# A change to a kernel

A Trainium2 kernel in raw Bass. Each change is traced through the code before it is run; then its result is given, and at the end why.

## The inputs

From the reference program:

~~~python
D_MODEL = 1024
BATCH = 1
SEQ = 512
DEPTH = 1
GRID_W = 64
CTX_LEN = 256
M_HEADS = 8
M_QK_DIM = 64
M_V_DIM = 128
M_QK = M_HEADS * M_QK_DIM
M_V = M_HEADS * M_V_DIM
M_CHUNK = 64
H_HEADS = 8
H_K_DIM = 128
H_V_DIM = 128
H_K = H_HEADS * H_K_DIM
H_V = H_HEADS * H_V_DIM
H_CHUNK = 16
FFN_HIDDEN = 2816
N_MOD = 9
EPS = 1e-6
PROJ_SIZES = (M_QK, M_QK, M_V, M_V, 2 * M_HEADS, 2 * M_HEADS,
              H_K, 2 * H_K, H_V, H_V, D_MODEL, D_MODEL)
ATTN_HEADS = 8
KV_HEADS = 2
HEAD_DIM = 64
Q_PER_KV = ATTN_HEADS // KV_HEADS
ATTN_WIDTH = ATTN_HEADS * HEAD_DIM
KV_WIDTH = KV_HEADS * HEAD_DIM
SSM_WIDTH = D_MODEL - ATTN_WIDTH
SSM_GROUP = 16
SSM_GROUPS = SSM_WIDTH // SSM_GROUP
SSM_STATE = 64
CMP_BLOCK = 32
CMP_STRIDE = 16
CMP_HIDDEN = 256
SEL_BLOCK = 64
SEL_TOPN = 16
WINDOW = 512
Q_BLOCK = 128
FORCE_SCORE = 1.0e4
ROPE_THETA = 10000.0
FFN_DIM = 2816
CONV_WIDTH = 3
NORM_EPS = 1e-6
IN_WIDTH = ATTN_WIDTH + 6 * KV_WIDTH + 3 * ATTN_HEADS + SSM_WIDTH
def setup_inputs(seed=0):
    out = dict(first_inputs(seed))
    for name, value in second_inputs(seed + 1).items():
        if name != "x":
            out[name + "_2"] = value
    return out
def setup_inputs(seed=0):
    import zlib
    import numpy as np
    out = dict(_drawn_inputs(seed))
    spreads = {}
    factors = {'lam_re_2': 200.0,
     'lam_im_2': 32.24,
     'log_step_2': 38.008,
     'b_re_2': 36.68,
     'b_im_2': 38.072,
     'c_re_2': 37.624,
     'c_im_2': 37.152}
    for name, (base, spread) in spreads.items():
        noise = np.random.default_rng([zlib.crc32(name.encode()), seed]).standard_normal(out[name].shape)
        drawn = base * np.exp(spread * noise) if base else spread * noise
        out[name] = jnp.asarray(drawn.astype(out[name].dtype))
    for name, factor in factors.items():
        out[name] = (out[name] * factor).astype(out[name].dtype)
    return out
~~~

## The kernel

This version passes the check below. Parts that the changes do not touch are left out, as marked.

~~~python
import math
from contextlib import ExitStack
import numpy as np
import concourse.bass as bass
from concourse import mybir
F32 = mybir.dt.float32
FR = mybir.dt.float32r
U8 = mybir.dt.uint8
ALU = mybir.AluOpType
ACT = mybir.ActivationFunctionType
AX = mybir.AxisListType
D = 1024
KT = 8
TL = 512
TC = 256
# ... lines 16 to 19 left out
GR1 = (4, 4, 4, 4, 4, 2)
# ... lines 21 to 58 left out
CH = 8
NC = TL // CH
def shape_constants():
# ... lines 62 to 74 left out
    half = 32
# ... lines 76 to 186 left out
    vec = {
        "cc": np.stack([f["c"][0].reshape(8, 128).T, f["c_ctx"].reshape(8, 128).T], 2).reshape(128, 16),
        "c2": cols(f["c_2"][0]),
        "ada_b": cols(f["ada_b"][0]), "ada2_b": cols(f["b_ada_2"][0]),
        "g_ffn1": cols(f["ffn1_norm"][0]), "g_mix": cols(f["mix_norm"][0]),
        "g_ffn2": cols(f["ffn2_norm"][0]), "g_fin": cols(f["final_norm"]),
# ... lines 193 to 215 left out
    def of(self, *event):
        self.n += self.by
        if self.value.setdefault(event, self.n) != self.n:
            raise ValueError(f"{event} happens twice")
        return self.sem, self.by
    def at(self, *event):
        return self, self.value.get(event, 0)
# ... lines 223 to 230 left out
    def wait_ge(self, signal, value):
        if self.counting:
            return
        if value <= 0:
            raise ValueError(f"no such event of {signal.value}")
        if self.met.get(id(signal), 0) < value:
            self.met[id(signal)] = value
            self.e.wait_ge(signal.sem, value)
class Ring:
    def __init__(self, bufs):
        self.bufs, self.of = list(bufs), {}
# ... lines 242 to 244 left out
    def take(self, w, *key):
        i, events = self.free.pop(0)
        for signal, *event in events:
            w.wait_ge(*signal.at(*event))
        self.of[key] = i
        return self.bufs[i]
    def give(self, key, *events):
        self.free.append((self.of[key], events))
    def __call__(self, *key):
        return self.bufs[self.of.get(key, 0)]
def mm(e, out, l, r, st, sp):
    return e.matmul(out, l, r, start=st, stop=sp)
# ... lines 257 to 271 left out
def build(nc, dr, out_dram, ctx):
    signals, rings = [], []
    def sig(name, by=1):
        signals.append(Signal(ctx.enter_context(nc.semaphore(name)), by))
# ... lines 276 to 296 left out
    def rows(ap, k):
        return ap.rearrange("p (k t) -> p k t", k=k)
# ... lines 299 to 303 left out
    X = al("x", KT * TL)
    xv = rows(X, KT)
# ... lines 306 to 314 left out
    YT = al("yt", 512)
    base = len(held)
    def vec(n):
        o, c = VOFF[n]
        return VECS[:, o:o + c]
# ... lines 320 to 327 left out
    modv = mod.rearrange("p (f c) -> p f c", c=2)
# ... lines 329 to 331 left out
    h1l, h1c, h2l = [sm(8) for _ in range(3)]
# ... lines 333 to 339 left out
    def m1(i, c=0):
        return modv[:, 8 * i:8 * i + 8, c]
    def m2(i):
        return mod2[:, 8 * i:8 * i + 8]
    XC = al("xc", KT * TC)
    xcv = rows(XC, KT)
# ... lines 346 to 356 left out
    HALF = (TL + TC) // 2
    FORMS = ("P1", "P2", "P3", "P5", "P7", "P6", "P4")
    NF = 4 * HALF
    FXH = al("fh", 7 * NF, FR)
    FXL = al("fl", 7 * NF, FR)
    back_to(len(held) - 1)
    FXF = al("ff", 7 * NF)
    def form(z, P):
        o = NF * FORMS.index(P)
        return z[:, o:o + NF]
# ... lines 367 to 370 left out
    f1_hid = pair("h", max(GR1), TL + TC)
    NOP = 7
    OPH = [al("oh", 512, FR) for _ in range(5)]
    OPL = [al("ol", 512, FR) for _ in range(5)]
# ... lines 375 to 381 left out
    T_W = YT[:, 0:HALF]
    masks = CSTS[:, COFF["rmF"][0]:NCST]
    T_U = [masks[:, HALF * i:HALF * i + HALF] for i in range(2)]
    T_V = masks[:, 2 * HALF:3 * HALF]
# ... lines 386 to 446 left out
    DN = [sm(2) for _ in range(2)]
# ... lines 448 to 472 left out
    A1 = al("a1", 1024)
# ... lines 474 to 547 left out
    banks = ring([p[:, :] for p in PS])
# ... lines 549 to 552 left out
    setup = sig("setup")
# ... lines 554 to 557 left out
    mvV = sig("mv_dve")
# ... lines 559 to 561 left out
    siluA, gateV, gateP = sig("ffn_silu"), sig("ffn_gate"), sig("ffn_gate_pool")
    hidA, hidP = sig("ffn_hid_hi"), sig("ffn_hid_lo")
# ... lines 564 to 566 left out
    def weight(key):
# ... lines 568 to 595 left out
    def act_square(e, w, name, src, T, k, sq, gain=1.0):
# ... lines 597 to 677 left out
    def amp(e, w, name, g, sc, dst):
        e.scalar_tensor_tensor(out=dst, in0=sc, scalar=1.0, in1=g, op0=ALU.add, op1=ALU.mult).then_inc(*setup.of(name))
    def half(e, w, name, v, dst):
        e.tensor_scalar(dst, v, 0.5, None, ALU.mult).then_inc(*setup.of(name))
# ... lines 682 to 728 left out
    def dve_start(e, w):
        w.wait_ge(*ld.at("vec"))
        e.memset(eps, EPS).then_inc(*setup.of("eps"))
        e.tensor_tensor(mx, lbl[:, :, 0, :], lbl[:, :, 1, :], ALU.max).then_inc(*setup.of("lb_max"))
        w.wait_ge(*setup.at("lb_max"))
        e.tensor_tensor(e0, lbl[:, :, 0, :], mx, ALU.subtract).then_inc(*setup.of("lb_sub0"))
        e.tensor_tensor(e1, lbl[:, :, 1, :], mx, ALU.subtract).then_inc(*setup.of("lb_sub1"))
        w.wait_ge(*smallA.at("e1"))
        w.wait_ge(*setup.at("lb_sub1"))
        e.tensor_tensor(mx, e0, e1, ALU.add).then_inc(*setup.of("lb_sum"))
        w.wait_ge(*setup.at("lb_sum"))
        e.reciprocal(mx, mx).then_inc(*setup.of("lb_inv"))
        w.wait_ge(*setup.at("lb_inv"))
        e.tensor_tensor(lb, e0, mx, ALU.mult).then_inc(*setup.of("lb"))
        w.wait_ge(*setup.at("lb"))
        e.tensor_scalar(olb, lb, -1.0, 1.0, ALU.mult, ALU.add).then_inc(*setup.of("olb"))
# ... lines 745 to 750 left out
        e.tensor_tensor(modv[:, 0:16, :], banks("rowT")[:, 0:32].rearrange("p (f c) -> p f c", c=2),
                        vec("ada_b")[:, 0:16].unsqueeze(2).to_broadcast([128, 16, 2]), ALU.add).then_inc(*setup.of("mod"))
        w.wait_ge(*setup.at("mod"))
        amp(e, w, "a1l", vec("g_ffn1"), m1(1), a1l)
        amp(e, w, "a1c", vec("g_ffn1"), m1(1, 1), a1c)
    MV = [("adat", u, 2 if u < 20 else 1) for u in range(8, 36)]
    MV_1 = len(MV)
    MV += [("adat2", u, 1) for u in range(24)]
    cbL, cbA = [sig(f"cb{i}", 16) for i in range(2)], sig("cb_act")
    def dve_mv(e, w, n):
        if n >= len(MV):
            return
        name, u, nv = MV[n]
        ap, there = weight((name, u, 2048))
        w.wait_ge(*cbA.at("c2" if n >= MV_1 else "c"))
        w.wait_ge(*there)
        for j in range(2):
            wv = ap[:, 1024 * j:1024 * j + 1024]
            f = 2 * u + j
            for c in range(nv):
                dst = modv[:, f, c:c + 1] if name == "adat" else mod2[:, f:f + 1]
                v = CB2 if name == "adat2" else CB[c]
                if c + 1 < nv and n + j:
# ... lines 774 to 786 stand in the diff
        e.tensor_tensor(modv[:, 24:40, 1], modv[:, 24:40, 1], vec("ada_b")[:, 24:40], ALU.add).then_inc(*setup.of("mod_c"))
        w.wait_ge(*setup.at("mod_c"))
        amp(e, w, "aml", vec("g_mix"), m1(4), aml)
        amp(e, w, "amc", vec("g_mix"), m1(4, 1), amc)
        amp(e, w, "a2l", vec("g_ffn2"), m1(7), a2l)
        half(e, w, "h2l", m1(8), h2l)
    def dve_mv_second(e, w):
        w.wait_ge(*mvV.at(len(MV) - 1, 1, 0))
        e.tensor_tensor(mod2, mod2, vec("ada2_b"), ALU.add).then_inc(*setup.of("mod2"))
        w.wait_ge(*setup.at("mod2"))
# ... lines 797 to 803 left out
    def split_hi(e, w, key, half_):
# ... lines 805 to 807 left out
        e.activation(hi[:, 0:key[2]], ap, ACT.Copy).then_inc(*hiA.of(key))
# ... lines 809 to 813 left out
    def split_hi1(e, w, key, high):
# ... lines 815 to 817 left out
        e.activation(hi[:, 0:key[2]], ap, ACT.Copy).then_inc(*hiA.of(key))
# ... lines 819 to 821 left out
    def split_lo1(e, w, key, high):
        ap, there = weight(key)
        w.wait_ge(*hiA.at(key))
        e.tensor_tensor(below(key), ap, high(key)[:, 0:key[2]].bitcast(F32), ALU.subtract).then_inc(*loV.of(key))
# ... lines 826 to 855 left out
        for i, ((name, src, T, gain, shift, rs, hi, lo), k) in enumerate(norm_seq(parts)):
# ... lines 857 to 865 left out
        for x, name, src, T, sq, gain, free in F.more["then"]:
            dve_square(e, w, name, T, m, sq)
    def pe_then(e, w, F):
        for x, name, src, T, sq, gain, free in F.more["then"]:
# ... lines 870 to 879 left out
            if F.more.get("tables") and F.tiles[i][0] == "in":
# ... lines 881 to 883 left out
    def act_ffn(e, w, F):
        hh_, hl_ = F.hid
        for i, (kind, n, q, j, key) in enumerate(F.tiles):
            if 2 <= i + 1 < len(F.tiles):
                split_hi(e, w, F.tiles[i + 1][4], F.more["half"])
            if F.more.get("tables") and i == 1:
                act_tables(e, w, 0)
                w.wait_ge(*cbL[1].at("c2"))
                e.activation(CB2, CB2, ACT.Silu).then_inc(*cbA.of("c2"))
# ... lines 893 to 902 left out
            for x, (xh, xl, T) in enumerate(F.xs):
                if F.more["gate"] == "swiglu":
                    w.wait_ge(*upP.at(F.name, j, 0, x))
                    s = F.more["sil"].take(w, F.name, j, x)
                    e.activation(s[:, 0:T], banks(F.name, j, 0, x)[:, 0:T], ACT.Silu).then_inc(*siluA.of(F.name, j, x))
# ... lines 908 to 942 left out
        for i, (kind, n, q, j, key) in enumerate(F.tiles):
            if 2 <= i + 1 < len(F.tiles):
                split_lo(e, w, F.tiles[i + 1][4], F.more["half"])
# ... lines 946 to 983 left out
                        e.scalar_tensor_tensor(out=dst[:, m, :], in0=banks(F.name, n, "dn", m, x)[:, o:o + T],
                                               scalar=g[:, m:m + 1], in1=dst[:, m, :], op0=ALU.mult,
                                               op1=ALU.add).then_inc(*accV.of(F.name, n, m, event))
                dve_second_rows(e, w, F, i)
    def pool_ffn(e, w, F):
        hh_, hl_ = F.hid
        for kind, n, q, j, key in F.tiles:
# ... lines 991 to 993 left out
            for x, (xh, xl, T) in enumerate(F.xs):
                if F.more["gate"] == "swiglu":
                    s = F.more["sil"](F.name, j, x)[:, 0:T]
                else:
                    zb, ub = F.more["bufs"]
                    s = ub(j, 0)
                    w.wait_ge(*siluA.at(F.name, j, x))
# ... lines 1001 to 1003 left out
                e.tensor_tensor(hl_[:, q, o:o + T], s, hh_[:, q, o:o + T].bitcast(F32),
                                ALU.subtract).then_inc(*hidP.of(F.name, j, x))
                o += T
    def pe_ffn(e, w, F):
# ... lines 1008 to 1013 left out
        def first_out(n, nk, wh, wl):
# ... lines 1015 to 1018 left out
            for ks in (range(nk - 1), (nk - 1,)):
                for y in range(2):
                    c = slice(128 * y, 128 * y + 128)
                    for x in range(len(F.xs)):
                        o, T = bounds[x]
                        b = banks(F.name, n, "dn", y, x)[:, 0:T]
                        for k in ks:
                            w.wait_ge(*hidP.at(F.name, sum(F.groups[:n]) + k, x))
# ... lines 1027 to 1030 left out
        kind, n, q, j, key = F.tiles[0]
        wh, wl = [rows(p, KT) for p in F.more["half"](key)]
        w.wait_ge(*loV.at(key))
        for x, (xh, xl, T) in enumerate(F.xs):
            for y in range(2):
                banks.take(w, F.name, j, y, x)
            for k in range(KT):
                for norm in F.more["norm"][x]:
                    w.wait_ge(*nlV.at(norm, k))
# ... lines 1040 to 1046 left out
        for i, (kind, n, q, j, key) in enumerate(F.tiles):
# ... lines 1048 to 1055 left out
            for y in range(2):
                c = slice(128 * y, 128 * y + 128)
                o = 0
                for x, (xh, xl, T) in enumerate(F.xs):
# ... lines 1060 to 1066 left out
                    elif kind == "out":
                        name = (F.name, n, "dn", 2 * q + y, x)
                        b = banks.take(w, *name)[:, 0:T]
                        for k in range(nk):
                            w.wait_ge(*hidP.at(F.name, sum(F.groups[:n]) + k, x))
                            m = pe_group3(e, b, wh, wl, c, hh_[:, :, o:o + T], hl_[:, :, o:o + T], k, k == 0, k == nk - 1)
                        m.then_inc(*dnP.of(F.name, n, 2 * q + y, x))
                        banks.give(name, (accV, F.name, n, 2 * q + y, F.more["emptied"][x]))
                    o += T
            if kind == "in" and F.more.get("tables"):
# ... lines 1077 to 1091 stand in the diff
    PARTS1 = [x for t in F1.tiles for x in parts1(t)]
# ... lines 1093 to 1102 stand in the diff
    def place(x):
        return PLACE1[x] % NOP
    def emptied1(w, x):
        i = PLACE1[x] - NOP
# ... lines 1107 to 1113 stand in the diff
        kind, j, P, *_ = x
        if kind == "in":
            if P not in PLAIN:
                return rows(OPF[place(x)], 4)
            k, c = PLAIN[P]
            return rows(weight(("f1i", j, 2048))[0], KT)[:, k:k + 4, c:c + 128]
        g = GR1[j]
        c = x[3]
        return weight(("f1o", 4 * j + P, 256 * g))[0][:, 512 * c:512 * c + 512]
    def here1(w, x):
        kind, j, P, *_ = x
        w.wait_ge(*weight(("f1i", j, 2048) if kind == "in" else ("f1o", 4 * j + P, 256 * GR1[j]))[1])
    def shaped(z, x):
        return rows(z[place(x)], 4) if x[0] == "in" else z[place(x)]
    def act_high1(e, w, x):
        if x[0] == "in" and x[2] not in PLAIN:
            w.wait_ge(*f1V.at("weight sum", x))
        else:
            here1(w, x)
            emptied1(w, x)
        e.activation(shaped(OPH, x), raw1(x), ACT.Copy).then_inc(*f1A.of("weight high", x))
    def dve_low1(e, w, x):
        w.wait_ge(*f1A.at("weight high", x))
        e.tensor_tensor(shaped(OPL, x), raw1(x), shaped(OPH, x).bitcast(F32), ALU.subtract).then_inc(*f1V.of("weight low", x))
    def dve_sum1(e, w, j, P):
        x = ("in", j, P)
        v = rows(weight(("f1i", j, 2048))[0], KT)
        a11, a12, a21, a22 = v[:, 0:4, 0:128], v[:, 4:8, 0:128], v[:, 0:4, 128:256], v[:, 4:8, 128:256]
        here1(w, x)
        emptied1(w, x)
        if P == "P5":
            a, b, op = a21, a22, ALU.add
        elif P == "P6":
            w.wait_ge(*f1V.at("weight sum", ("in", j, "P5")))
            a, b, op = raw1(("in", j, "P5")), a11, ALU.subtract
        elif P == "P3":
            w.wait_ge(*f1V.at("weight sum", ("in", j, "P6")))
            a, b, op = a12, raw1(("in", j, "P6")), ALU.subtract
        else:
            a, b, op = a11, a21, ALU.subtract
        e.tensor_tensor(raw1(x), a, b, op).then_inc(*f1V.of("weight sum", x))
    def sp_ffn1(e, w):
        def get(tile):
            load(e, w, tile[4], (f1V, "weight low", parts1(tile)[-1]))
        get(F1.tiles[0])
        get(F1.tiles[1])
        e.dma_start(CB[0], dr["crow"][:, 0:1024]).then_inc(*cbL[0].of("c"))
        e.dma_start(CB[1], dr["crow"][:, 1024:2048]).then_inc(*cbL[1].of("ctx"))
        for i in range(len(F1.tiles)):
            for c in range(FIRST1[i], FIRST1[i] + UNITS1[i]):
                name, u, nv = MV[c]
                load(e, w, (name, u, 2048), (mvV, c, 1, nv - 1))
# ... lines 1166 to 1172 stand in the diff
    def act_form(e, w, P, src):
        e.activation(form(FXH, P), form(FXF, src), ACT.Copy).then_inc(*f1A.of("form high", P))
    def act_norm1(e, w):
        def full(i):
            (name, src, T, gain, shift, rs), k = x_seq[i]
            y, b = ybuf1[i % 3], shift[:, k:k + 1]
            w.wait_ge(*f1V.at("scaled", name, k))
            if name == "x":
                e.activation(stage(k, 0), y[:, 0:HALF], ACT.Identity, bias=b).then_inc(*f1A.of("filled", "first", k))
# ... lines 1182 to 1218 stand in the diff
            if i >= 3:
                w.wait_ge(*f1A.at("filled", x_seq[i - 3][0][0], x_seq[i - 3][1]))
# ... lines 1221 to 1275 stand in the diff
        q = j - sum(GR1[:n])
        if n:
            w.wait_ge(*dnP.at("f1", n - 1, 7, 1))
        w.wait_ge(*gateV.at("f1", j, half))
        e.activation(hh_[:, q, HALF * half:HALF * half + HALF], T_V if half else T_W, ACT.Copy).then_inc(*hidA.of("f1", j, half))
    def act_ffn1(e, w):
        act_norm1(e, w)
        w.wait_ge(*cbL[0].at("c"))
        w.wait_ge(*cbL[1].at("ctx"))
        for v in CB:
            e.activation(v, v, ACT.Silu).then_inc(*cbA.of("c" if v is CB[1] else "first"))
        for i, (kind, n, q, j, key) in enumerate(F1.tiles):
            after = parts1(F1.tiles[i + 1]) if i + 1 < len(F1.tiles) else []
# ... lines 1289 to 1295 stand in the diff
                    w.wait_ge(*gateV.at("f1", j - 2, 0))
                e.activation(T_U[j % 2], banks("f1", j, "P1")[:, 0:HALF], ACT.Copy).then_inc(*f1A.of("copied", j, "P1"))
                high(*after[1:3])
                w.wait_ge(*f1V.at("combined", j, "C11"))
                e.activation(T_W, T_W, ACT.Silu).then_inc(*siluA.of("f1", j, 0))
                high(*after[3:5])
                w.wait_ge(*f1V.at("combined", j, "C12"))
                e.activation(T_V, T_V, ACT.Silu).then_inc(*siluA.of("f1", j, 1))
                high(*after[5:6])
                act_high_hid(e, w, j, 1)
                high(*after[6:7])
                act_high_hid(e, w, j, 0)
            else:
# ... lines 1309 to 1313 left out
                high(*after)
        for key in HGK[0:2]:
            split_hi1(e, w, key, hg_hi)
        act_then(e, w, F1, 3)
    def dve_ffn1(e, w):
        w.wait_ge(*setup.at("a1c"))
        dve_norm1(e, w)
        for i, (kind, n, q, j, key) in enumerate(F1.tiles):
            after = parts1(F1.tiles[i + 1]) if i + 1 < len(F1.tiles) else []
            sums = bool(after) and after[0][0] == "in"
            u = list(range(FIRST1[i], FIRST1[i] + UNITS1[i]))
# ... lines 1325 to 1332 stand in the diff
                for x in some:
                    dve_low1(e, w, x)
            def added(P):
                if sums:
                    dve_sum1(e, w, after[0][1], P)
# ... lines 1338 to 1343 stand in the diff
                added("P5")
                units(u[1:])
                w.wait_ge(*f1A.at("copied", j, "P1"))
                if j:
                    w.wait_ge(*hidP.at("f1", j - 1, 0))
                joined("P2", "C11", T_W, t_u)
                low(*after[1:2])
                added("P6")
                if sums:
                    low(*after[2:3])
                w.wait_ge(*f1V.at("combined", j, "C11"))
                joined("P6", "U2", t_u, t_u)
                if j:
                    w.wait_ge(*hidA.at("f1", j - 1, 1))
                    w.wait_ge(*hidP.at("f1", j - 1, 1))
                w.wait_ge(*f1V.at("combined", j, "U2"))
# ... lines 1360 to 1362 left out
                w.wait_ge(*f1V.at("combined", j, "V"))
                if j:
                    w.wait_ge(*gateV.at("f1", j - 1, 1))
# ... lines 1366 to 1370 left out
                w.wait_ge(*f1V.at("combined", j, "C22"))
# ... lines 1372 to 1374 left out
                w.wait_ge(*siluA.at("f1", j, 1))
                e.tensor_tensor(T_V, T_V, T_Y, ALU.mult).then_inc(*gateV.of("f1", j, 1))
                if sums:
                    low(*after[5:6])
                w.wait_ge(*f1V.at("combined", j, "U3"))
                joined("P4", "C21", t_u, t_u, ALU.subtract)
                w.wait_ge(*siluA.at("f1", j, 0))
                w.wait_ge(*f1V.at("combined", j, "C21"))
                e.tensor_tensor(T_W, T_W, t_u, ALU.mult).then_inc(*gateV.of("f1", j, 0))
# ... lines 1384 to 1393 left out
            else:
                low(*after)
                units(u[0:1])
            if n == LAST1 and q == 3:
                for key in HGK[0:2]:
                    split_lo1(e, w, key, hg_hi)
            for m in (2 * q, 2 * q + 1):
                if n == LAST1 and q and m < 7:
                    for k in (2 * q - 2, 2 * q - 1) if m % 2 == 0 else ():
                        dve_then(e, w, F1, k)
# ... lines 1404 to 1410 stand in the diff
                    e.scalar_tensor_tensor(out=dst[:, m, :], in0=banks("f1", n, "dn", m, x)[:, o:o + T],
                                           scalar=g[:, m:m + 1], in1=dst[:, m, :], op0=ALU.mult,
                                           op1=ALU.add).then_inc(*accV.of("f1", n, m, event))
            if sums:
                added("P3")
                low(*after[3:7])
            units(u[1:])
    def pool_ffn1(e, w):
        hh_, hl_ = f1_hid
        for kind, n, q, j, key in F1.tiles:
            if kind == "in":
                for half in (1, 0):
                    c = slice(HALF * half, HALF * half + HALF)
                    w.wait_ge(*hidA.at("f1", j, half))
                    e.tensor_tensor(hl_[:, q, c], T_V if half else T_W, hh_[:, q, c].bitcast(F32),
                                    ALU.subtract).then_inc(*hidP.of("f1", j, half))
    def pe_ffn1(e, w):
        hh_, hl_ = f1_hid
        def product(j, P):
            x = ("in", j, P)
            b = banks.take(w, "f1", j, P)
# ... lines 1432 to 1444 stand in the diff
                    if P == "P1":
                        banks.give(("f1", j, P), (f1A, "copied", j, P))
                    else:
                        banks.give(("f1", j, P), (f1V, "combined", j, read[P]))
                continue
            xs = parts1(F1.tiles[i])
            w.wait_ge(*f1V.at("weight low", xs[-1]))
# ... lines 1452 to 1460 stand in the diff
            def done(y, x, m):
                m.then_inc(*dnP.of("f1", n, 2 * q + y, x))
                banks.give(("f1", n, "dn", 2 * q + y, x), (accV, "f1", n, 2 * q + y, F1.more["emptied"][x]))
            four = [(y, x) for y in range(2) for x in range(2)]
            if q == 0:
                for y, x in four:
                    banks.take(w, "f1", n, "dn", y, x)
                for y, x in four:
                    for k in range(j - 1):
                        step(y, x, k)
# ... lines 1471 to 1494 left out
    def act_mix(e, w):
# ... lines 1496 to 1499 left out
        for k in range(KT):
            src, dst = columns(xms, x1h, k)
            w.wait_ge(*nmV.at("mx", k))
            e.activation(dst, src, ACT.Identity, bias=m1(3)[:, k:k + 1]).then_inc(*pmA.of(k))
# ... lines 1504 to 1510 left out
    def dve_mix(e, w):
        w.wait_ge(*end1[0].at(*end1[1:]))
        w.wait_ge(*setup.at("h2l"))
        w.wait_ge(*statA.at("mx", "exp"))
        for k in range(KT + 1):
# ... lines 1516 to 1518 left out
            if k:
                src, hi = columns(xms, x1h, k - 1)
# ... lines 1521 to 1578 left out
    FILL = [("whf", 0, "l", "b0", 0), ("whf", 0, "l", "b0", 1), ("whf", 0, "c", "b0", 2), ("whf", 1, "l", "b1", 0),
# ... lines 1580 to 1673 left out
    def act_hgrn(e, w):
        for item, *a in HG:
            if item == "fill":
                h, p = a
                name, half_, which, dst, part = FILL[p]
# ... lines 1679 to 1872 left out
    def pe_hgrn(e, w):
        def square(o, l, r, c, st=True, sp=True):
            return mm(e, o[:, 128 * c:128 * c + 128], l, r, st, sp)
        def first():
# ... lines 1877 to 1889 left out
        for item, *a in HG:
            if item == "fill":
                h, p = a
                name, half_, which, dst, part = FILL[p]
# ... lines 1894 to 2175 left out
    NTB = [XC[:, 516:774], XC[:, 774:1032]]
# ... lines 2177 to 2239 left out
    def dve_scan(e, w):
        split_lo1(e, w, MGK[0], mg_hi)
        for item, n in ML[2:]:
# ... lines 2243 to 2253 left out
            elif item == "div":
                for hf in range(2):
                    nt, dn = NTB[hf], DN[hf]
# ... lines 2257 to 2548 left out
    def act_tables(e, w, j):
# ... lines 2550 to 2557 left out
        jt, step = tab_step(j)
# ... lines 2559 to 2580 left out
    def dve_tables(e, w, j):
# ... lines 2582 to 2584 left out
        if j == 0:
# ... lines 2586 to 2592 left out
            tt(t1, s5c["ph"].unsqueeze(2).to_broadcast(wide), powers, ALU.mult).then_inc(*tbV.of("phm"))
            tt(t0, s5c["ls"].unsqueeze(2).to_broadcast(wide), powers, ALU.mult).then_inc(*tbV.of("lsm"))
# ... lines 2595 to 2601 left out
        jt, step = tab_step(j)
# ... lines 2603 to 2608 left out
        if step == 0:
            if jt == 0:
# ... lines 2611 to 2613 left out
                tt(p, p, T5[:, 0:288].unsqueeze(1).to_broadcast([128, 4, 288]), ALU.mult).then_inc(*tbV.of("pow"))
# ... lines 2615 to 2632 left out
            full = [128, 8, CH, 16]
# ... lines 2634 to 2643 left out
            tt(A1, A1, T5[:, 0:1024], ALU.add).then_inc(*tbV.of(jt, "A"))
# ... lines 2645 to 2668 left out
    def pe_tables(e, w, j):
        WP, WQ, CA, c, s, mg = s5_table(T5)
        jt, step = tab_step(j)
# ... lines 2672 to 2680 left out
        if step == 2:
            for v in range(2):
                b = banks.take(w, "tk", jt, v)
                w.wait_ge(*tbV.at(jt, "CA"))
                for g in range(4):
                    m = mm(e, b[0:16, 128 * g:128 * g + 128], BM[:, 4 * v + g, :],
                           CA[:, 4 * v + g, 0:CH, :].rearrange("p m c -> p (m c)"), True, True)
                m.then_inc(*tbP.of(jt, "K", v))
                banks.give(("tk", jt, v), (tbA, jt, "K", v))
    nfV, finV = sig("last_norm"), sig("last_norm_sum")
# ... lines 2691 to 2698 stand in the diff
    end2 = (accV, "f2", len(GR2) - 1, 7, 0)
    endN = (nfV, "fin", 7)
    def act_ffn2(e, w):
        w.wait_ge(*statP.at("n2"))
        act_rsqrt(e, w, "n2", banks("n2"), TL, D, f2_tmp[4])
        act_norm3(e, w, f2_parts, f2_tmp[0:3])
        w.wait_ge(*nlV.at("n2", KT - 1))
        act_ffn(e, w, F2)
        w.wait_ge(*statP.at("fin"))
        act_rsqrt(e, w, "fin", banks("fin"), TL, D, f2_tmp[4])
    def dve_ffn2(e, w):
        w.wait_ge(*endG[0].at(*endG[1:]))
        dve_norm3(e, w, f2_parts, f2_tmp[0:3])
        w.wait_ge(*nlV.at("n2", KT - 1))
# ... lines 2713 to 2716 left out
        e.tensor_tensor(f2_tmp[5], banks("b2"), f2_tmp[4], ALU.mult).then_inc(*finV.of("sum"))
        w.wait_ge(*finV.at("sum"))
# ... lines 2719 to 2730 left out
    def sp_b2(e, w):
# ... lines 2732 to 2740 left out
        w.wait_ge(*rpV.at(5, "sum"))
# ... lines 2742 to 2757 left out
    def act_proj(e, w):
        def first_parts(r):
            w.wait_ge(*rpV.at(r, "add"))
            for h in range(2):
                E, hi, lo = stacked(r, h)
                e.activation(hi, roped(r)[1][E, :], ACT.Copy).then_inc(*hqA.of(r, h))
        for r, name in enumerate(ROPE):
# ... lines 2765 to 2767 left out
            if r >= 2:
                w.wait_ge(*rpV.at(r - 2, "sum"))
# ... lines 2770 to 2777 left out
        for i in range(2):
            w.wait_ge(*prP.at("s", i))
            e.activation(rows(us[:, i, :], CH), banks("pr", "s", i).rearrange("p (k t) -> p t k", t=CH), ACT.Copy).then_inc(*usA.of(i))
        b2_half.give((B2K[4],), (prP, "s", 1))
        w.wait_ge(*rpV.at(6, "sum"))
# ... lines 2783 to 2788 left out
        for i in range(2, 4):
            w.wait_ge(*prP.at("s", i))
            e.activation(rows(us[:, i, :], CH), banks("pr", "s", i).rearrange("p (k t) -> p t k", t=CH), ACT.Copy).then_inc(*usA.of(i))
# ... lines 2792 to 2820 left out
                e.tensor_tensor(x1, x1, x2_, ALU.add).then_inc(*rpV.of(r, "add"))
# ... lines 2822 to 2824 left out
                    e.tensor_tensor(lo, x1[E, :], hi.bitcast(F32), ALU.subtract).then_inc(*rpV.of(r, "sum" if h else 0))
# ... lines 2826 to 2957 left out
    AU = [(n // 8, n % 8, 128 * (n // 8 + 1)) for n in range(32)]
# ... lines 2959 to 3150 left out
                    e.tensor_reduce(r, scv, AX.X, ALU.add).then_inc(*cmV.of(n, "sum"))
# ... lines 3152 to 3437 left out
    F3 = Ffn("f3", "f3i", "f3o", GR2, [(*f3_x, TL)], f3_hid, gate="conv", half=f3_half, conv=(cw, vec("conv_b")),
             bufs=(ring(ZB), ring(UB)), into=[(0, 0, TL, xv, m2(5), 0)], emptied=(0,),
             norm=(("n3",),), then=[(0, "out", xv, TL, Q3, None, None)])
# ... lines 3441 to 3551 left out
~~~

## The check

Each version is built for the chip and then run in the instruction-level simulator with its race detector on. The run must end, and the outputs must be finite and agree with the reference within bounds. A version can fail by a data race, a semaphore race, a deadlock, NaN or inf, wrong values, a read of memory that it has not written, or a refusal by the build. The simulator fills memory that was never written with NaN and refuses most reads of bytes that still belong to an earlier tile.

## Change 1, to the kernel above

~~~diff
--- before.py
+++ after.py
@@ -774,13 +774,15 @@
                     w.wait_ge(*(mvV.at(n, 0, 0) if j else mvV.at(n - 1, 1, 0)))
                 e.scalar_tensor_tensor(out=JUNK if c + 1 < nv else wv, in0=wv, scalar=1.0, in1=v, op0=ALU.mult,
                                        op1=ALU.mult, accum_out=dst).then_inc(*mvV.of(n, j, c))
-    def dve_mv_first(e, w):
-        w.wait_ge(*mvV.at(3, 1, 1))
-        e.tensor_tensor(modv[:, 16:24, :], modv[:, 16:24, :],
-                        vec("ada_b")[:, 16:24].unsqueeze(2).to_broadcast([128, 8, 2]), ALU.add).then_inc(*setup.of("mod_1"))
-        w.wait_ge(*setup.at("mod_1"))
-        half(e, w, "h1l", m1(2), h1l)
-        half(e, w, "h1c", m1(2, 1), h1c)
+    def dve_mv_first(e, w, c):
+        f = slice(16 + 2 * c, 18 + 2 * c)
+        m = slice(2 * c, 2 * c + 2)
+        w.wait_ge(*mvV.at(c, 1, 1))
+        e.tensor_tensor(modv[:, f, :], modv[:, f, :], vec("ada_b")[:, f].unsqueeze(2).to_broadcast([128, 2, 2]),
+                        ALU.add).then_inc(*setup.of("mod_1", c))
+        w.wait_ge(*setup.at("mod_1", c))
+        e.tensor_scalar(h1l[:, m], modv[:, f, 0], 0.5, None, ALU.mult).then_inc(*setup.of("h1l", c))
+        e.tensor_scalar(h1c[:, m], modv[:, f, 1], 0.5, None, ALU.mult).then_inc(*setup.of("h1c", c))
     def dve_mv_end(e, w):
         w.wait_ge(*mvV.at(MV_1 - 1, 1, 0))
         e.tensor_tensor(modv[:, 24:72, 0], modv[:, 24:72, 0], vec("ada_b")[:, 24:72], ALU.add).then_inc(*setup.of("mod_l"))
@@ -1077,15 +1079,16 @@
                 pe_tables(e, w, j)
         pe_then(e, w, F)
     F1 = Ffn("f1", "f1i", "f1o", GR1, [(None, None, HALF)] * 2, f1_hid,
-             into=[(0, 0, HALF, xv[:, :, 0:HALF], h1l, "first"), (1, 0, TL - HALF, xv[:, :, HALF:TL], h1l, 0),
-                   (1, TL - HALF, TC, xcv, h1c, 1)],
-             emptied=("first", 1),
+             into=[(0, 0, TL, xv, h1l, 0), (1, 0, TC, xcv, h1c, 1)], emptied=(0, 1),
              then=[(0, "mx", xv, TL, Q1X, None, None), (1, "mc", xcv, TC, Q1C, None, None)])
     end1 = (accV, "f1", len(GR1) - 1, 7, 1)
     LAST1 = len(GR1) - 1
-    PLAIN = {"P1": (0, 0), "P2": (4, 0), "P4": (4, 128)}
+    PLAIN = {"P1": (0, 0), "P2": (4, 0), "P4": (4, 128), "A0": (0, 0), "A1": (4, 0), "U0": (0, 128), "U1": (4, 128)}
+    WHOLE1 = 2
     def order1(j):
-        return ("P1", "P2", "P5", "P6", "P7", "P3", "P4") if j else ("P1", "P2", "P5", "P7", "P3", "P6", "P4")
+        if j < WHOLE1:
+            return ("A0", "U0", "A1", "U1")
+        return ("P1", "P2", "P5", "P6", "P7", "P3", "P4")
     def parts1(tile):
         kind, n, q, j, key = tile
         return [("in", j, P) for P in order1(j)] if kind == "in" else [("out", n, q, c) for c in range((j + 1) // 2)]
@@ -1093,10 +1096,12 @@
     PLACE1 = {x: i for i, x in enumerate(PARTS1)}
     UNITS1 = []
     for kind_, n_, q_, *_r in F1.tiles:
-        if kind_ == "in":
-            UNITS1.append(1)
+        if n_ == 0:
+            UNITS1.append(1 if (kind_, q_) in (("in", 3), ("out", 0), ("out", 1), ("out", 2)) else 0)
+        elif n_ < 3:
+            UNITS1.append(1 if kind_ == "out" else 0)
         else:
-            UNITS1.append(1 if q_ == 1 and n_ < 4 or q_ == 3 and n_ < 2 else 0)
+            UNITS1.append(1 if n_ < LAST1 else 0)
     FIRST1 = [sum(UNITS1[:i]) for i in range(len(UNITS1))]
     assert sum(UNITS1) == MV_1 and max(GR1) == 4
     f1P, f1A, f1V = sig("f1_product"), sig("f1_act"), sig("f1_dve")
@@ -1107,7 +1112,7 @@
         if i >= 0:
             kind, n, q, *_ = PARTS1[i]
             if kind == "in":
-                w.wait_ge(*f1P.at(n, q))
+                w.wait_ge(*f1P.at(n, *((("AU".index(q[0]), 1) if n < WHOLE1 and q[1] == "1" else (q,)))))
             else:
                 w.wait_ge(*dnP.at("f1", n, 2 * q + 1, 1))
     def raw1(x):
@@ -1166,7 +1171,12 @@
             if i + 2 < len(F1.tiles):
                 get(F1.tiles[i + 2])
     x_parts = [("x", xv, TL, a1l, m1(0), RSL), ("c", xcv, TC, a1c, m1(0, 1), RSC)]
-    x_seq = [(part, k) for part in x_parts for k in range(KT)]
+    x_seq = [(part, k) for k in range(KT) for part in x_parts]
+    def normed(z, k, h):
+        if h and k < 4:
+            return f1_hid[z][:, 2 + k // 2, HALF * (k % 2):HALF * (k % 2) + HALF]
+        P = "P3" if h else ("P1", "P2")[k // 4]
+        return rows(form((FXH, FXL)[z], P), 4)[:, k % 4, :]
     def stage(k, h):
         P = (("P5", "P7"), ("P4", "P6"))[k // 4][h]
         return rows(form(FXF, P), 4)[:, k % 4, :]
@@ -1182,37 +1192,28 @@
                 e.activation(stage(k, 1)[:, 0:TL - HALF], y[:, HALF:TL], ACT.Identity, bias=b).then_inc(*f1A.of("filled", name, k))
             else:
                 e.activation(stage(k, 1)[:, TL - HALF:HALF], y[:, 0:TC], ACT.Identity, bias=b).then_inc(*f1A.of("filled", name, k))
-        def high(P):
-            act_high1(e, w, ("in", 0, P))
-        high("P1")
-        for i in range(4):
-            full(i)
-        w.wait_ge(*f1A.at("filled", "first", 3))
-        act_form(e, w, "P1", "P5")
-        for i in range(4, 8):
-            full(i)
-        w.wait_ge(*f1A.at("filled", "first", 7))
-        act_form(e, w, "P2", "P4")
-        high("P2")
-        for i in range(8, 12):
-            full(i)
-        high("P5")
-        for i in range(12, 16):
-            full(i)
-        w.wait_ge(*f1A.at("filled", "c", 7))
-        act_form(e, w, "P3", "P6")
-        w.wait_ge(*f1V.at("form sum", "P5"))
-        act_form(e, w, "P5", "P5")
-        high("P7")
-        w.wait_ge(*f1V.at("form sum", "P7"))
-        act_form(e, w, "P7", "P7")
-        high("P3")
-        high("P6")
-        w.wait_ge(*f1V.at("form sum", "P6"))
-        act_form(e, w, "P6", "P6")
-        high("P4")
-        w.wait_ge(*f1V.at("form sum", "P4"))
-        act_form(e, w, "P4", "P4")
+        def high(j, *some):
+            for P in some:
+                act_high1(e, w, ("in", j, P))
+        high(0, "A0", "U0")
+        for k in range(KT):
+            full(2 * k)
+            full(2 * k + 1)
+            for h, name in ((0, "first"), (1, "c")):
+                w.wait_ge(*f1A.at("filled", name, k))
+                e.activation(normed(0, k, h), stage(k, h), ACT.Copy).then_inc(*f1A.of("normed high", k, h))
+            if k == 1:
+                high(0, "A1", "U1")
+            if k == 6:
+                high(1, "A0", "U0")
+        high(1, "A1", "U1")
+        for P in ("P5", "P7", "P6", "P4"):
+            w.wait_ge(*f1V.at("form sum", P))
+            act_form(e, w, P, P)
+            if P == "P5":
+                high(2, "P1", "P2")
+            if P == "P7":
+                high(2, "P5")
     def dve_norm1(e, w):
         def scaled(i):
             (name, src, T, gain, shift, rs), k = x_seq[i]
@@ -1221,55 +1222,45 @@
             w.wait_ge(*statA.at(name, "exp"))
             e.scalar_tensor_tensor(out=ybuf1[i % 3][:, 0:T], in0=src[:, k, :], scalar=gain[:, k:k + 1], in1=rs[:, 0:T],
                                    op0=ALU.mult, op1=ALU.mult).then_inc(*f1V.of("scaled", name, k))
-        def low(P, src):
+        def normed_low(k):
+            for h in range(2):
+                w.wait_ge(*f1A.at("normed high", k, h))
+                e.tensor_tensor(normed(1, k, h), stage(k, h), normed(0, k, h).bitcast(F32),
+                                ALU.subtract).then_inc(*f1V.of("normed low", k, h))
+        def low(P):
             w.wait_ge(*f1A.at("form high", P))
-            e.tensor_tensor(form(FXL, P), form(FXF, src), form(FXH, P).bitcast(F32), ALU.subtract).then_inc(*f1V.of("form low", P))
+            e.tensor_tensor(form(FXL, P), form(FXF, P), form(FXH, P).bitcast(F32), ALU.subtract).then_inc(*f1V.of("form low", P))
         def diff(P, a, b):
             e.tensor_tensor(form(FXF, P), form(FXF, a), form(FXF, b), ALU.subtract).then_inc(*f1V.of("form sum", P))
-        def weights(P):
-            dve_low1(e, w, ("in", 0, P))
-        for i in range(4):
-            scaled(i)
-        weights("P1")
-        scaled(4)
-        scaled(5)
-        low("P1", "P5")
-        scaled(6)
-        scaled(7)
-        weights("P2")
-        scaled(8)
-        scaled(9)
-        low("P2", "P4")
-        for i in range(10, 14):
-            scaled(i)
-        dve_sum1(e, w, 0, "P5")
-        w.wait_ge(*f1A.at("filled", "c", 3))
-        w.wait_ge(*f1V.at("form low", "P1"))
+        def weights(j, *some):
+            for P in some:
+                dve_low1(e, w, ("in", j, P))
+        for k in range(KT):
+            scaled(2 * k)
+            scaled(2 * k + 1)
+            if k == 0:
+                weights(0, "A0", "U0")
+            else:
+                normed_low(k - 1)
+            if k == 2:
+                weights(0, "A1", "U1")
+        normed_low(KT - 1)
+        weights(1, "A0", "U0", "A1", "U1")
         diff("P5", "P7", "P5")
-        scaled(14)
-        scaled(15)
-        dve_sum1(e, w, 0, "P7")
-        dve_sum1(e, w, 0, "P6")
-        w.wait_ge(*f1A.at("filled", "c", 7))
         diff("P7", "P6", "P7")
-        weights("P5")
-        low("P3", "P6")
-        dve_sum1(e, w, 0, "P3")
         w.wait_ge(*f1V.at("form sum", "P5"))
-        w.wait_ge(*f1V.at("form low", "P3"))
         diff("P6", "P6", "P5")
+        low("P5")
+        weights(2, "P1", "P2")
         w.wait_ge(*f1V.at("form sum", "P6"))
-        low("P5", "P5")
-        weights("P7")
-        w.wait_ge(*f1V.at("form low", "P2"))
         diff("P4", "P6", "P4")
-        low("P7", "P7")
-        weights("P3")
-        weights("P6")
+        dve_sum1(e, w, 2, "P5")
+        dve_sum1(e, w, 2, "P6")
+        weights(2, "P5")
+        low("P7")
         w.wait_ge(*f1V.at("form sum", "P4"))
-        low("P6", "P6")
-        weights("P4")
-        low("P4", "P4")
+        low("P6")
+        low("P4")
     def act_high_hid(e, w, j, half):
         hh_, hl_ = f1_hid
         n = next(i for i in range(len(GR1)) if j < sum(GR1[:i + 1]))
@@ -1289,7 +1280,18 @@
             def high(*some):
                 for x in some:
                     act_high1(e, w, x)
-            if kind == "in":
+            if kind == "in" and j < WHOLE1:
+                for half in range(2):
+                    w.wait_ge(*f1P.at(j, 0, half))
+                    if j:
+                        w.wait_ge(*hidP.at("f1", j - 1, half))
+                    e.activation(T_V if half else T_W, banks("f1", j, 0, half)[:, 0:HALF],
+                                 ACT.Silu).then_inc(*siluA.of("f1", j, half))
+                for half in range(2):
+                    act_high_hid(e, w, j, half)
+                if j == WHOLE1 - 1:
+                    high(*after[3:7])
+            elif kind == "in":
                 high(*after[0:1])
                 w.wait_ge(*f1P.at(j, "P1"))
                 if j >= 2:
@@ -1325,8 +1327,8 @@
             def units(some):
                 for c in some:
                     dve_mv(e, w, c)
-                    if c == 3:
-                        dve_mv_first(e, w)
+                    if c < 4:
+                        dve_mv_first(e, w, c)
                     if c == MV_1 - 1:
                         dve_mv_end(e, w)
             def low(*some):
@@ -1338,6 +1340,19 @@
             def joined(P, event, out, a, op=ALU.add):
                 w.wait_ge(*f1P.at(j, P))
                 e.tensor_tensor(out, a, banks("f1", j, P)[:, 0:HALF], op).then_inc(*f1V.of("combined", j, event))
+            if kind == "in" and j < WHOLE1:
+                if j == WHOLE1 - 1:
+                    added("P7")
+                    added("P3")
+                    low(*after[3:5])
+                for half in range(2):
+                    t = T_V if half else T_W
+                    w.wait_ge(*siluA.at("f1", j, half))
+                    w.wait_ge(*f1P.at(j, 1, half))
+                    e.tensor_tensor(t, t, banks("f1", j, 1, half)[:, 0:HALF], ALU.mult).then_inc(*gateV.of("f1", j, half))
+                if j == WHOLE1 - 1:
+                    low(*after[5:7])
+                continue
             if kind == "in":
                 t_u = T_U[j % 2]
                 low(*after[0:1])
@@ -1404,7 +1419,7 @@
                 if n == LAST1 and m == 7:
                     dve_then(e, w, F1, 6)
                 for x, o, T, dst, g, event in F1.more["into"]:
-                    w.wait_ge(*setup.at("h1c"))
+                    w.wait_ge(*setup.at("h1c", m // 2))
                     w.wait_ge(*dnP.at("f1", n, m, x))
                     if n:
                         w.wait_ge(*accV.at("f1", n - 1, m, event))
@@ -1432,13 +1447,48 @@
             wh, wl = rows(OPH[place(x)], 4), rows(OPL[place(x)], 4)
             xh, xl = rows(form(FXH, P), 4), rows(form(FXL, P), 4)
             w.wait_ge(*f1V.at("weight low", x))
-            if j == 0:
-                w.wait_ge(*f1V.at("form low", P))
+            if j == WHOLE1:
+                w.wait_ge(*f1V.at("normed low", KT - 1, 1) if P in ("P1", "P2", "P3") else f1V.at("form low", P))
             for k in range(4):
                 m = pe_group3(e, b[:, 0:HALF], wh, wl, slice(0, 128), xh, xl, k, k == 0, k == 3)
             m.then_inc(*f1P.of(j, P))
         read = {"P2": "C11", "P5": "V", "P6": "U2", "P7": "U3", "P3": "C12", "P4": "C21"}
+        def whole(j):
+            b = {}
+            for y in range(2):
+                for h in range(2):
+                    b[y, h] = banks.take(w, "f1", j, y, h)[:, 0:HALF]
+            def step(y, h, k):
+                x = ("in", j, ("A0", "A1", "U0", "U1")[2 * y + k // 4])
+                w.wait_ge(*f1V.at("weight low", x))
+                if j == 0:
+                    w.wait_ge(*f1V.at("normed low", k, h))
+                wh, wl = rows(OPH[place(x)], 4)[:, k % 4, :], rows(OPL[place(x)], 4)[:, k % 4, :]
+                mm(e, b[y, h], wh, normed(0, k, h), k == 0, False)
+                mm(e, b[y, h], wh, normed(1, k, h), False, False)
+                m = mm(e, b[y, h], wl, normed(0, k, h), False, k == KT - 1)
+                if k == KT - 1:
+                    m.then_inc(*f1P.of(j, y, h))
+                elif k == 3 and h:
+                    m.then_inc(*f1P.of(j, "AU"[y] + "0"))
+            if j == 0:
+                for k in range(KT):
+                    for h in range(2):
+                        for y in range(2):
+                            step(y, h, k)
+            else:
+                for ks in (range(4), range(4, KT)):
+                    for y in range(2):
+                        for h in range(2):
+                            for k in ks:
+                                step(y, h, k)
+            for h in range(2):
+                banks.give(("f1", j, 0, h), (siluA, "f1", j, h))
+                banks.give(("f1", j, 1, h), (gateV, "f1", j, h))
         for i, (kind, n, q, j, key) in enumerate(F1.tiles):
+            if kind == "in" and j < WHOLE1:
+                whole(j)
+                continue
             if kind == "in":
                 for P in order1(j):
                     product(j, P)
@@ -1452,9 +1502,10 @@
             def step(y, x, k):
                 at = place(xs[k // 2])
                 wh, wl = rows(OPH[at], 2), rows(OPL[at], 2)
-                c, t = slice(128 * y, 128 * y + 128), slice(HALF * x, HALF * x + HALF)
-                b = banks("f1", n, "dn", 2 * q + y, x)[:, 0:HALF]
-                w.wait_ge(*hidP.at("f1", sum(GR1[:n]) + k, x))
+                c, t = slice(128 * y, 128 * y + 128), (slice(0, TL), slice(TL, TL + TC))[x]
+                b = banks("f1", n, "dn", 2 * q + y, x)[:, 0:(TL, TC)[x]]
+                w.wait_ge(*hidP.at("f1", sum(GR1[:n]) + k, 0))
+                w.wait_ge(*hidP.at("f1", sum(GR1[:n]) + k, 1))
                 mm(e, b, wh[:, k % 2, c], hh_[:, k, t], k == 0, False)
                 mm(e, b, wh[:, k % 2, c], hl_[:, k, t], False, False)
                 return mm(e, b, wl[:, k % 2, c], hh_[:, k, t], False, k == j - 1)
@@ -2691,8 +2742,14 @@
     B2K = [("w2q", 0, 2048), ("w2q", 1, 2048), ("w2k", 0, 2048), ("w2c", 0, 2048), ("w2s", 0, 2048), ("w2s", 1, 2048),
            ("w2vg", 0, 1120), ("w2vg", 1, 1120)]
     sil2 = ring(f2_tmp[0:3])
+    PER2 = {5: 2, 6: 1, 9: 2, 10: 2, 11: 2, 12: 2, 14: 2, 15: 1, 19: 1, 20: 2, 21: 2, 22: 2, 23: 2, 24: 1}
+    ROWS2, c = {}, MV_1
+    for i, n in PER2.items():
+        ROWS2[i] = range(c, c + n)
+        c += n
+    assert c == len(MV)
     F2 = Ffn("f2", "f2i", "f2o", GR2, [(*f2_x, TL)], f2_hid, gate="swiglu", half=f2_half, sil=sil2, into=[(0, 0, TL, xv, h2l, 0)], emptied=(0,),
-             norm=(("n2",),), tables=True, rows2={i: (MV_1 + i - 3,) for i in range(3, 27)},
+             norm=(("n2",),), tables=True, rows2=ROWS2,
              then=[(0, "fin", xv, TL, Q2[0], None, None),
                    (0, "b2", xv, TL, Q2[1], vec("g_fin"), (finV, "sum"))])
     f2_parts = [("n2", xv, TL, a2l, m1(6), f2_tmp[4], *f2_x)]
~~~

### Trace

1. Hunks in order.
- `dve_mv_first` becomes one call per unit c, over `modv` rows 16+2c and 17+2c, with keyed events `mod_1`, `h1l`, `h1c`.
- F1's `into` goes from three pieces to two, 512 and 256 columns wide.
- `WHOLE1 = 2`, and `order1` gives tiles 0 and 1 the parts A0, U0, A1, U1.
- `UNITS1` redistributes the 28 row units.
- `emptied1` maps the new parts to `f1P` events.
- `x_seq` is reordered, and `normed` places the normed halves in forms P1, P2, P3 and in `f1_hid` rows 2 and 3.
- `act_norm1` and `dve_norm1` are rewritten.
- Branches for `j < WHOLE1` enter `act_ffn1`, `dve_ffn1` and `pe_ffn1`.
- The down product uses 512 and 256 columns, and `ROWS2` spreads the second set of units.

2. `dve_mv_first`. Unit c has u = 8+c, so its dots land in `f = 2*u + j`, rows 16+2c and 17+2c, which is the slice. `mvV.at(c, 1, 1)` is the last of that unit's four dots, and `mod_1` is waited on before the halves. Group 0 schedules units at in 3 and at out 0, 1, 2. The wait `setup.at("h1c", m // 2)` at out q needs unit q, issued at the tile before. Closed.

3. `UNITS1` total. Group 0 gives 4, groups 1 and 2 give 4 outs each (8), groups 3 and 4 give 8 each (16), the last gives 0. The sum is 28, equal to `MV_1`. `PER2` sums to 24, which satisfies its assert.

4. Down product. Hidden columns 0:384 and 384:768 hold tokens 0 to 767 with the context from 512, so slices 0:512 and 512:768 match `xv` and `xcv`. 512 fp32 is 2048 bytes, one PSUM bank, which the Trainium skill's PSUM page gives as the limit of a matmul output. Each slice 0:512 crosses both halves, and both `hidP` waits are present.

5. Does `normed` in `f1_hid` rows 2 and 3 get overwritten early? Row 2 is written for j = 2, after `gateV.at("f1", 2, half)`, which follows products of tile 2. PE has by then passed `whole(1)` in order, and the skill says MATMULs start and complete in program order. Closed.

6. The DVE forms. Removed waits include `f1V.at("form low", "P1")`, `"P2"` and `"P3"`, each a guard of a later write over a stage that DVE itself read. Now `diff("P5", "P7", "P5")` and then `diff("P7", "P6", "P7")` follow with no wait, so P7 is read and then overwritten on the same queue. Is that a race? In `dve_mv`, the c = 0 dot reads `wv` into `JUNK` and the c = 1 dot writes `wv` with no wait between them, in the passing version. That is the same kind of same-queue write after read, on identical addresses and by a second instruction that itself reads what it overwrites in place, so for these two instructions it is evidently accepted. The reads after writes keep their waits: `form sum P5` before P6's diff, and `form sum P6` before P4's.

7. Slots. Positions are j=0: 0 to 3; j=1: 4 to 7; j=2: P1 8, P2 9, P5 10, P6 11, P7 12, P3 13, P4 14, with seven slots. U1 of tile 1 (7) waits `f1P.at(0, "A0")`, raised at k = 3, h = 1. P2 of tile 2 (9) waits for A1 of tile 0 as `f1P.at(0, 0, 1)`, raised at k = 7. P6 (11) waits `f1P.at(1, "A0")`. Each name is produced in `whole`.

8. `dve_sum1(e, w, 2, "P6")` inside `dve_norm1` therefore waits on `whole(1)`. That needs four banks beyond those of `whole(0)`, whose gate banks are released only after the norm. Eight banks exist on the chip, and two times four fit if the ring `PS` holds all eight. The lines defining `PS` are left out, so nothing rests on this.

9. `act_norm1` issues weight highs for tile 2 only for P1, P2 (`high(2, "P1", "P2")`) and P5 (`high(2, "P5")`). Who issues P6 and P7 of tile 2? The only remaining place is ACT's tile 1 branch, `if j == WHOLE1 - 1: high(*after[3:7])`, where `after` is (P1, P2, P5, P6, P7, P3, P4), so `[3:7]` is P6, P7, P3, P4.

10. What precedes it on ACT at j = 1? Two SiLUs, then `for half in range(2): act_high_hid(e, w, j, half)`. That function holds `w.wait_ge(*gateV.at("f1", j, half))`, so ACT stops at `gateV("f1", 1, 0)` before P6's high is issued.

11. DVE at j = 1 runs `added("P7")`, `added("P3")`, then `low(*after[3:5])`, which is P6 and P7. `dve_low1` opens with `w.wait_ge(*f1A.at("weight high", x))` for x = ("in", 2, "P6"). The two gate multiplies that do `.then_inc(*gateV.of("f1", j, half))` stand after this in the same branch.

12. Can either wait be satisfied otherwise? `gateV("f1", 1, 0)` has one producer, because `of` refuses a repeated event, and it is DVE's later instruction. The value of `f1A` for P6's high is reached only by ACT's own later increment, since `f1A` counts ACT events in issue order and tile 1's SiLUs go to `siluA`. The filter `met` drops a wait only when an equal or larger value was already waited on; DVE waited on nothing later than P5's high. So DVE waits on ACT and ACT waits on DVE, whatever the timing.

13. Would tile 0 do the same? At j = 0 neither branch runs `high` or `low`; DVE issues gate 0 freely and ACT's hidden high follows. The cycle exists at tile 1 alone.

14. Remaining places. PE's `whole(1)` can finish, so the stop does not depend on it. PLAIN views for A0, A1, U0, U1 are columns (0, 0), (4, 0), (0, 128), (4, 128), correct for the two 128-column blocks. In the new hunks no operand breaks an engine rule.

15. Weighing. No earlier certain race, unwritten read or refusal turned up. The same-queue overwrites of step 6 have a precedent, and the bank count of step 8 would only lead to another deadlock. The cycle of steps 10 and 11 holds on every schedule: ACT at `gateV("f1", 1, 0)` and DVE at the high of ("in", 2, "P6"). The forecast is a deadlock in the second tile of the first feed-forward.

Verdict before the run: it deadlocks (chance of passing: 4 in 100).

### Result

The version deadlocked.

~~~text
DeadlockException: Deadlock detected!
simulate(): machine quiescent with 49 timeline(s) still parked — deadlock:
  core 0 I-10322: parked on SemWait { wait: SyncWait { sync_type: semaphore, id: 140, ant_name: Some("f1_dve"), wait_mode: sem_ge_imm, wait_value: Some(56), wait_reg: None }, receive_overhead_ns: 29 }
  core 0 I-4030: parked on SemWait { wait: SyncWait { sync_type: semaphore, id: 139, ant_name: Some("f1_act"), wait_mode: sem_ge_imm, wait_value: Some(56), wait_reg: None }, receive_overhead_ns: 7 }
  core 0 I-85: parked on SemWait { wait: SyncWait { sync_type: semaphore, id: 140, ant_name: Some("f1_dve"), wait_mode: sem_ge_imm, 
~~~

## Trying a fix

Steps 10 and 11 found it. The `f1_act` 56 awaited by I-4030 counts to the high of ("in", 2, "P6"); I-10322's `f1_dve` 56 is its low. I-85's line is cut. A repair must issue that high before `act_high_hid`; ACT can supply it without a gate.

~~~diff
--- before.py
+++ after.py
@@ -1288,8 +1288,8 @@
                     e.activation(T_V if half else T_W, banks("f1", j, 0, half)[:, 0:HALF],
                                  ACT.Silu).then_inc(*siluA.of("f1", j, half))
+                if j == WHOLE1 - 1:
+                    high(*after[3:7])
                 for half in range(2):
                     act_high_hid(e, w, j, half)
-                if j == WHOLE1 - 1:
-                    high(*after[3:7])
             elif kind == "in":
                 high(*after[0:1])
~~~

The four highs wait only for the sums of P6, P7 and P3, which DVE issues before its first low of that tile, for the loaded weight and for products of `whole(1)`. None waits for `gateV`, so the cycle opens. Counts follow the new order by themselves. Left-out lines remain the risk: memory shared with `f1_hid` rows 2 and 3, and slots for the doubled loads of `ROWS2`. The printed later waits all find earlier producers, so a pass is more likely than not. Chance of passing: 76 in 100.

The patched version passed the check.

The run confirms that the cycle is gone and that nothing it hid fails the check; the patched version was not run on a chip. The patch cures the fault. The cause's "must issue that high before `act_high_hid`" is false: moving DVE's `low(*after[3:5])` behind the gate multiplies would also serve. P3 and P4 need not have moved: half 0's hidden high now stands behind P4's wait for the last product. The forecast's memory and slot risks guessed at left-out lines.

## Why change 1 failed

The rule comes from the code: each engine's stream meets its waits in order, so two streams stop for good when each awaited increment stands behind the other's wait. Before the change tile 1 took the branch for split products, where ACT issues `high(*after[3:5])` ahead of both `act_high_hid` calls. A chip would hang too, by the same waits; not run.

The trace in hindsight. The forecast was right. Steps 10 and 11 decided it.

Step 12 is false where it says "DVE waited on nothing later than P5's high". That high is `f1_act` 53; DVE afterwards waited on the form highs of P6 (54) and P4 (55). Both are below 56, so the filter still drops nothing and the cycle stands.

Step 8 left the bank count open for want of the `PS` lines. Its "four banks beyond those of `whole(0)`" is too strict: the first bank that `whole(0)` gives back is freed by ACT's tile 0 SiLU, which does not wait on that DVE sum, so three more would do. The first result settles the rest: DVE got past `dve_sum1(e, w, 2, "P6")`, so `whole(1)` obtained its banks.

The same-queue overwrites of step 6 also stand in the patched version, which passed with the race detector on.

To carry over. When a change reorders work in two in-order engine streams, set the new branches side by side and check that each wait's increment is issued before the other engine's wait that depends on this one. Here that meant a weight high placed after a gate wait, against a weight low placed before the gate.
